# A change to a kernel

A Trainium2 kernel in Tile. Each change is traced through the code before it is run; then its result is given, and at the end why.

## The inputs

From the reference program:

~~~python
D_MODEL = 1024
BATCH = 1
SEQ = 256
DEPTH = 1
MIX_WIDTH = D_MODEL
HEAD_DIM = 64
A_WIDTH = D_MODEL // 4
B_WIDTH = D_MODEL // 2
C_WIDTH = D_MODEL // 4
A_HEADS = A_WIDTH // HEAD_DIM
B_HEADS = B_WIDTH // HEAD_DIM
C_GROUPS = C_WIDTH // HEAD_DIM
IN_COLS = 2 * A_WIDTH + 3 * B_WIDTH + 2 * C_WIDTH
CHUNK = 128
MOBA_BLOCK = 256
MOBA_TOPK = 3
Q_BLK = 64
CONV_WIDTH = 31
MEM_LEN = 256
X_HEADS = 4
X_HEAD_DIM = D_MODEL // X_HEADS
D_FF = 4 * D_MODEL
EPS = 1e-6
DEPTH_2 = 2
N_MIXERS = 3
GRID_W = 64
Q_BLOCK = 128
D_FF_2 = 2816
FFN_RES = 0.5
DIFF_HEAD_DIM = 64
DIFF_HEADS = D_MODEL // (2 * DIFF_HEAD_DIM)
ROPE_THETA = 500000.0
ROPE_DIMS = DIFF_HEAD_DIM // 4
NA_HEAD_DIM = 64
NA_HEADS = D_MODEL // NA_HEAD_DIM
NA_WIN_H = 8
NA_WIN_W = 16
GQA_HEAD_DIM = 64
GQA_Q_HEADS = D_MODEL // GQA_HEAD_DIM
GQA_KV_HEADS = GQA_Q_HEADS // 4
AXIAL_THETA = 10000.0
N_A = len(range(0, DEPTH_2, N_MIXERS))
N_B = len(range(1, DEPTH_2, N_MIXERS))
_drawn_inputs = setup_inputs
def setup_inputs(seed=0):
    out = dict(first_inputs(seed))
    for name, value in second_inputs(seed + 1).items():
        if name != "x":
            out[name + "_2"] = value
    return out
def setup_inputs(seed=0):
    import zlib
    import numpy as np
    out = dict(_drawn_inputs(seed))
    spreads = {}
    factors = {'gate_ln_g': 10.465,
     'gate_ln_b': 21.841,
     'b_s': 16.519,
     'conv_gn_b': 12.221,
     'na_rpb_2': 5.675,
     'b_dw': 3.172,
     'conv_gn_g': 2.922,
     'diff_lambda_2': 2.835}
    for name, (base, spread) in spreads.items():
        noise = np.random.default_rng([zlib.crc32(name.encode()), seed]).standard_normal(out[name].shape)
        drawn = base * np.exp(spread * noise) if base else spread * noise
        out[name] = __import__('jax').numpy.asarray(drawn.astype(out[name].dtype))
    for name, factor in factors.items():
        out[name] = (out[name] * factor).astype(out[name].dtype)
    return out
~~~

## The kernel

This version passes the check below. Parts that the changes do not touch are left out, as marked.

~~~python
import math
from contextlib import ExitStack, contextmanager
import numpy as np
import concourse.bass as bass
import concourse.tile as tile
from concourse import mybir
F32 = mybir.dt.float32
F32R = mybir.dt.float32r
AF = mybir.ActivationFunctionType
ALU = mybir.AluOpType
AX = mybir.AxisListType
SEQ = 256
D = 1024
KT = 8
EPS = 1e-6
BIG = 1e30
LAM_INIT = 0.8 - 0.6 * math.exp(-0.3 * 0)
LATE = 300
SIDE_TAPS = 6
PHASES = ["mix", "cross", "rffn", "s00", "diff", "s01", "s10", "na", "s11"]
GAINS = {
    "mix": (("pre_mix_g", 0), ("post_mix_g", 0), 1.0),
    "cross": (("pre_x_g", 0), ("post_x_g", 0), 1.0),
    "rffn": (("pre_ffn_g", 0), ("post_ffn_g", 0), 1.0),
    "s00": (("norm_g_2", 0, 0), ("norm_g_2", 0, 1), 0.5),
    "diff": (("norm_g_2", 0, 2), ("norm_g_2", 0, 3), 1.0),
    "s01": (("norm_g_2", 0, 4), ("norm_g_2", 0, 5), 0.5),
    "s10": (("norm_g_2", 1, 0), ("norm_g_2", 1, 1), 0.5),
    "na": (("norm_g_2", 1, 2), ("norm_g_2", 1, 3), 1.0),
    "s11": (("norm_g_2", 1, 4), ("norm_g_2", 1, 5), 0.5),
}
GAIN_ROWS = [("mem_g", 0)] + [GAINS[p][j] for p in PHASES for j in (0, 1)]
SWIGLU = {
    "s00": ("ffn1_wg_2", "ffn1_wu_2", "ffn1_wd_2", 0),
    "s01": ("ffn2_wg_2", "ffn2_wu_2", "ffn2_wd_2", 0),
    "s10": ("ffn1_wg_2", "ffn1_wu_2", "ffn1_wd_2", 1),
    "s11": ("ffn2_wg_2", "ffn2_wu_2", "ffn2_wd_2", 1),
}
def rows(name, k, c0=0, n=1024, idx=0):
    return ((name, idx, k, c0, n),)
def cols(name, c0, idx=0):
    return tuple((name, idx, k, c0, 128) for k in range(KT))
class Slots:
    def __init__(self, pool, name, n):
        self.pool, self.name = pool, name
        self.free = [f"{name}{i}" for i in range(n)]
        self.held = {}
        self.low = n
        self.count = 0
    def get(self, shape, dtype=F32):
        tag = self.free.pop(0)
        self.low = min(self.low, len(self.free))
        self.count += 1
        t = self.pool.tile(shape, dtype, name=f"{tag}_{self.count}", tag=tag, bufs=1)
        self.held[id(t)] = (t, tag)
        return t
    def put(self, *ts):
        for t in ts:
            self.free.append(self.held.pop(id(t))[1])
class Kernel:
    def __init__(self, ctx, tc, aps, specs, out, phases):
        self.tc, self.nc, self.aps, self.out = tc, tc.nc, aps, out
        self.specs, self.phases = specs, phases
        nc = self.nc
        con = ctx.enter_context(tc.tile_pool(name="con", bufs=1))
        big = ctx.enter_context(tc.tile_pool(name="big", bufs=1))
        psum = ctx.enter_context(tc.tile_pool(name="psum", bufs=1, space=bass.MemoryType.PSUM))
        self.con = con
        self.stat = ctx.enter_context(tc.tile_pool(name="stat", bufs=12))
        self.RAW = Slots(big, "raw", 4)
        self.WHL = Slots(big, "whl", 11)
        self.L = Slots(big, "big", 6)
        self.S = Slots(big, "sml", 19)
        self.B = Slots(psum, "bank", 8)
        self.x = con.tile([128, 2, D], F32, name="x")
        self.ident = con.tile([128, 128], F32, name="ident")
        self.mhalf = con.tile([128, 16], F32, name="mhalf")
        nc.vector.memset(self.mhalf, -0.5)
        self.klo = [con.tile([128, 2, SEQ], F32R, name=f"klo{i}") for i in range(3)]
        for t in self.klo:
            nc.gpsimd.memset(t[64:128, 0].bitcast(F32), 0.0)
            nc.gpsimd.memset(t[0:64, 1].bitcast(F32), 0.0)
        self.n_klo = 0
        self.n_dma = self.n_split = self.n_use = 0
        self.ready = {}
        self.flip = 0
        self.bg = []
        self.pend = None
        self.half_done = []
    def w_dma(self, most=1 << 30):
        while self.n_dma < min(len(self.specs), most) and self.RAW.free:
            t = self.RAW.get([128, 1024])
            self.nc.sync.dma_start(out=t, in_=self.aps["w"][self.n_dma])
            self.ready[self.n_dma] = t
            self.n_dma += 1
    def w_hi(self, n=1):
        for _ in range(n):
            i = self.n_split
            if i >= self.n_dma or not self.WHL.free:
                return
            raw = self.ready[i]
            t = self.WHL.get([128, 2, 1024], F32R)
            with self.later_by(LATE):
                self.nc.scalar.activation(out=t[:, 0], in_=raw, func=AF.Copy)
            self.half_done.append((i, raw, t))
            self.n_split += 1
    def w_lo(self):
        for i, raw, t in self.half_done:
            with self.later_by(LATE):
                self.nc.vector.tensor_sub(out=t[:, 1], in0=raw, in1=t[:, 0].bitcast(F32))
            self.RAW.put(raw)
            self.ready[i] = t
        self.half_done = []
        self.w_dma()
    @contextmanager
    def later_by(self, n):
        was = self.tc.cur_priority
        self.tc.cur_priority = was + n
        yield
        self.tc.cur_priority = was + 1
    def pump(self, n=1):
        for _ in range(n):
            self.w_hi()
            self.w_lo()
        self.background(3)
    def background(self, n):
        for _ in range(min(n, len(self.bg))):
            self.bg.pop(0)()
    def W(self, spec):
        assert self.specs[self.n_use] == spec, (self.n_use, self.specs[self.n_use], spec)
        self.w_lo()
        self.w_dma()
        while self.n_split <= self.n_use:
            was = self.n_split
            self.w_hi()
            self.w_lo()
            assert self.n_split > was, "no room for a weight piece"
        t = self.ready.pop(self.n_use)
        self.n_use += 1
        return t
    def done(self, p):
        self.WHL.put(p)
        self.pump(2 if len(self.WHL.free) > 2 else 1)
    def st(self, n=1):
        return self.stat.tile([128, 16], F32, name="st", tag="st")[:, :n]
    def mm3(self, out, ah, al, bh, bl, first, last):
        mm = self.nc.tensor.matmul
        mm(out, lhsT=ah, rhs=bh, start=first, stop=False)
        mm(out, lhsT=ah, rhs=bl, start=False, stop=False)
        mm(out, lhsT=al, rhs=bh, start=False, stop=last)
    def hilo(self, hi, lo, src):
        self.nc.scalar.activation(out=hi, in_=src, func=AF.Copy)
        self.nc.vector.tensor_sub(out=lo, in0=src, in1=hi.bitcast(F32))
    def table(self, func):
        self.nc.scalar.activation(out=self.st(), in_=self.mhalf[:, 0:1], func=func)
    def evac(self, out, src):
        self.flip ^= 1
        if self.flip:
            self.nc.scalar.activation(out=out, in_=src, func=AF.Copy)
        else:
            self.nc.vector.tensor_copy(out=out, in_=src)
    def rsqrt(self, out, ms, scale=None):
        n = ms.shape[-1]
        t = self.st(n)
        if scale is None:
            self.nc.gpsimd.tensor_scalar(out=t, in0=ms, scalar1=EPS, scalar2=None, op0=ALU.add)
        else:
            self.nc.gpsimd.tensor_scalar(
                out=t, in0=ms, scalar1=scale, scalar2=EPS, op0=ALU.mult, op1=ALU.add
            )
        self.nc.gpsimd.tensor_tensor(out=out, in0=t, in1=self.mhalf[:, :n], op=ALU.pow)
    def rsqrt2(self, out, a, b):
        t = self.st()
        self.nc.gpsimd.tensor_scalar(
            out=t, in0=a, scalar1=b, scalar2=EPS, op0=ALU.add, op1=ALU.add
        )
        self.nc.gpsimd.tensor_tensor(out=out, in0=t, in1=self.mhalf[:, :1], op=ALU.pow)
    def load_gain(self, row):
        g = []
        for j in range(2):
            t = self.S.get([128, 512])
            self.nc.sync.dma_start(out=t, in_=self.aps["gains"][GAIN_ROWS.index(row), :, 512 * j : 512 * j + 512])
            g.append(t)
        return g
    def gains_for(self, ph):
        i = self.phases.index(ph)
        self.post_g = self.load_gain(GAINS[ph][1])
        self.pre_g = self.load_gain(GAINS[self.phases[i + 1]][0]) if i + 1 < len(self.phases) else None
    def pre_vec(self, half, ss, gain, src=None):
        nc = self.nc
        src = self.x if src is None else src
        r = self.st()
        self.rsqrt2(r, ss[:, 0:1], ss[:, 1:2])
        h = []
        for j in range(2):
# ... lines 196 to 199 left out
            )
            h.append(t)
        return h
    def squares(self, half, src=None):
        src = self.x if src is None else src
        ss = self.st(2)
        junk = self.S.get([128, 512])
        for j in range(2):
            self.nc.scalar.activation(
                out=junk, in_=src[:, half, 512 * j : 512 * j + 512], func=AF.Square,
                scale=1.0 / 32, accum_out=ss[:, j : j + 1],
            )
        self.S.put(junk)
        return ss
    def chain(self, half, acc, factor, dst):
        nc = self.nc
        ss, s2 = self.st(2), self.st(2)
        r = self.st()
        yg = []
        for j in range(2):
            t = self.S.get([128, 512])
            yg.append(t)
            junk = self.S.get([128, 512])
            nc.scalar.activation(
                out=junk, in_=acc[j], func=AF.Square, scale=1.0 / 32, accum_out=ss[:, j : j + 1]
            )
            nc.vector.scalar_tensor_tensor(
# ... lines 227 to 234 left out
        for j in range(2):
            xs = self.x[:, half, 512 * j : 512 * j + 512]
            nc.vector.scalar_tensor_tensor(
                out=xs, in0=yg[j], scalar=r, in1=xs, op0=ALU.mult, op1=ALU.add
            )
            if self.pre_g is None:
                nc.sync.dma_start(
                    out=self.out[128 * half : 128 * half + 128, 512 * j : 512 * j + 512], in_=xs
                )
            else:
                nc.scalar.activation(
                    out=yg[j], in_=xs, func=AF.Square, scale=1.0 / 32, accum_out=s2[:, j : j + 1]
                )
        self.S.put(*yg)
        if half:
            self.S.put(*self.post_g)
        self.w_lo()
        if self.pre_g is None:
            return
        yield
# ... lines 255 to 257 left out
        yield
        if not dst:
            dst.extend(self.new_feat())
        for j in range(2):
# ... lines 262 to 264 left out
    def to_feat(self, half, h, dst):
        for j in range(2):
            self.feat4(half, h[j], dst[j])
        self.S.put(*h)
    def feat4(self, half, src, dst, n=4, k0=0):
        b = self.B.get([128, 512])
        for c in range(n):
            self.nc.tensor.transpose(b[:, 128 * c : 128 * c + 128], src[:, 128 * c : 128 * c + 128], self.ident)
        s = b[:, : 128 * n].rearrange("p (k t) -> p k t", k=n)
        sl = slice(128 * half, 128 * half + 128)
        self.hilo(dst[:, k0 : k0 + n, 0, sl], dst[:, k0 : k0 + n, 1, sl], s)
        self.B.put(b)
    def feat_both(self, src, dst, n, k0):
        b = self.B.get([128, 512])
        for c in range(n):
            for half in range(2):
                o = 256 * c + 128 * half
                self.nc.tensor.transpose(b[:, o : o + 128], src(half)[:, 128 * c : 128 * c + 128], self.ident)
        s = b[:, : 256 * n].rearrange("p (k t) -> p k t", k=n)
        self.hilo(dst[:, k0 : k0 + n, 0], dst[:, k0 : k0 + n, 1], s)
        self.B.put(b)
    def new_feat(self):
        return [self.L.get([128, 4, 2, SEQ], F32R) for _ in range(2)]
    def kt(self, ft, k, half=None):
        t = ft[k // 4]
        sl = slice(0, SEQ) if half is None else slice(128 * half, 128 * half + 128)
        return t[:, k % 4, 0, sl], t[:, k % 4, 1, sl]
    def tok_piece(self, acc, lhs, p, first, last):
        for j in range(2):
            self.tok_half(acc, lhs, p, j, first, last)
    def tok_half(self, acc, lhs, p, j, first, last):
        c = slice(512 * j, 512 * j + 512)
        self.mm3(acc[j], lhs[0], lhs[1], p[:, 0, c], p[:, 1, c], first, last)
    def feat_cols(self, out, p, ft):
        for k in range(KT):
            c = slice(128 * k, 128 * k + 128)
            xh, xl = self.kt(ft, k)
            self.mm3(out, p[:, 0, c], p[:, 1, c], xh, xl, k == 0, k == KT - 1)
    def feat_wide(self, out, p, ft):
        mm = self.nc.tensor.matmul
        for k in range(KT):
            c = slice(128 * k, 128 * k + 128)
            x = ft[k // 4][:, k % 4].rearrange("p a t -> p (a t)")
            if k < KT - 1:
                mm(out, lhsT=p[:, 0, c], rhs=x, start=k == 0, stop=False)
            mm(out[:, :SEQ], lhsT=p[:, 1, c], rhs=x[:, :SEQ], start=False, stop=False)
            if k == KT - 1:
                mm(out, lhsT=p[:, 0, c], rhs=x, start=False, stop=True)
    def add_parts(self, out, b):
        self.nc.scalar.activation(out=out, in_=b[:, SEQ:], func=AF.Copy)
        self.nc.vector.tensor_tensor(out=out, in0=out, in1=b[:, :SEQ], op=ALU.add)
        self.B.put(b)
    def piece_pass(self, acc, x, p, part, first, last):
        for j in range(2):
            c = slice(512 * j, 512 * j + 512)
            self.nc.tensor.matmul(acc[j], lhsT=x, rhs=p[:, part, c], start=first, stop=last)
    def xstage(self, ft, specs, each, mid=None, early=None):
        ps = []
        for half in range(2):
# ... lines 324 to 343 left out
    def step(self):
        if self.pend is not None:
            next(self.pend, None)
# ... lines 347 to 359 left out
        for n, (first, lhs, get, after) in enumerate(lag1):
# ... lines 361 to 374 left out
    def later(self, spec):
        cell = []
        def get():
            if not cell:
                cell.append(self.W(spec))
            return cell[0]
        return get
    def ffn(self, ph, ft):
# ... lines 383 to 395 left out
        plan, LAG = self.ffn_plan(nf, nch, relu)
        hid = {}
        tok = {}
        def hid_of(f):
            if f // 4 not in hid:
                hid[f // 4] = self.L.get([128, 4, 2, SEQ], F32R)
            return hid[f // 4]
        def each(half, b):
            ts = []
            if relu:
# ... lines 406 to 418 left out
        def chunk(half):
            for j, t in enumerate(tok[half]):
                self.feat4(half, t, hid_of(4 * j))
                self.S.put(t)
# ... lines 423 to 469 left out
    def hk(self, hid, f, half):
        t = hid[f // 4]
        sl = slice(128 * half, 128 * half + 128)
        return t[:, f % 4, 0, sl], t[:, f % 4, 1, sl]
    @staticmethod
    def ffn_plan(nf, nch, relu):
        LAG = 7
        step = 2 if relu else 1
        ups = [list(range(f, f + step)) for f in range(nch, nf, step)]
        plan, d = [], 0
# ... lines 480 to 490 left out
        rest = list(range(d, total))
        if rest:
            plan.append(([], rest))
        return plan, LAG
    def values(self, ft, specs, mid=None):
        v = self.L.get([128, 2, D])
        def each(half, acc):
            for j in range(2):
                self.evac(v[:, half, 512 * j : 512 * j + 512], acc[j])
            self.B.put(*acc)
        self.xstage(ft, specs, each, mid)
        return v
    def value_parts(self, ft, specs, mid=None):
        v = [self.L.get([128, 2, D], F32R) for _ in range(2)]
        def each(half, acc):
            for j in range(2):
                c = slice(512 * j, 512 * j + 512)
                self.hilo(v[0][:, half, c], v[1][:, half, c], acc[j])
            self.B.put(*acc)
        self.xstage(ft, specs, each, mid)
        return v
    def scale_rows(self, e, sm, r):
        self.nc.vector.reciprocal(out=r, in_=sm)
        for half in range(2):
            self.nc.vector.tensor_scalar(
                out=e[:, half], in0=e[:, half], scalar1=r[:, half : half + 1], scalar2=None, op0=ALU.mult
            )
    def turn_parts(self, e):
        b = self.B.get([128, 512])
        for kt in range(2):
            for half in range(2):
                c = 256 * kt + 128 * half
                self.nc.tensor.transpose(b[:, c : c + 128], e[:, half, 128 * kt : 128 * kt + 128], self.ident)
        self.S.put(e)
        t = [self.S.get([128, 512], F32R) for _ in range(2)]
        self.hilo(t[0], t[1], b)
        self.B.put(b)
        return t
    def weigh(self, out, v, t, c):
        for kt in range(2):
            q = slice(256 * kt, 256 * kt + 256)
            self.mm3(out, v[0][:, kt, c], v[1][:, kt, c], t[0][:, q], t[1][:, q], kt == 0, kt == 1)
    def qk_parts(self, qsrc, ksrc, scale):
# ... lines 534 to 550 left out
        return q, k, kl
    def qk_product(self, out, parts, x, c):
        q, k, kl = parts
        n = out.shape[-1]
        self.nc.tensor.matmul(out, lhsT=q[:, x, c], rhs=k[:, x, 0:n], start=True, stop=False)
        self.nc.tensor.matmul(out, lhsT=q[:, x, c], rhs=kl[:, x, 0:n], start=False, stop=True)
    def hilo_scaled(self, hi, lo, src, scale):
        self.nc.scalar.activation(out=hi, in_=src, func=AF.Copy, scale=scale)
        self.nc.vector.scalar_tensor_tensor(
            out=lo, in0=src, scalar=scale, in1=hi.bitcast(F32), op0=ALU.mult, op1=ALU.subtract
        )
    def turn(self, e):
        b = self.B.get([128, 512])
        for kt in range(2):
            for half in range(2):
                c = 256 * kt + 128 * half
                self.nc.tensor.transpose(b[:, c : c + 128], e[:, half, 128 * kt : 128 * kt + 128], self.ident)
        self.S.put(e)
        t = self.S.get([128, 512])
        self.evac(t, b)
        self.B.put(b)
        return t
    def out_items(self, name, ot, idx=0):
        items = []
        for k in range(KT):
            get = self.later(rows(name, k, idx=idx))
            after = (lambda k=k: self.L.put(ot[k // 4])) if k % 4 == 3 else None
            items.append((k == 0, lambda half, k=k: self.kt(ot, k, half), get, after))
        return items
    def out_part(self, acc, items):
        for first, lhs, get, _ in items:
            self.tok_piece(acc, lhs(0), get(), first, False)
            self.pump()
    def out_rest(self, acc, items):
        for first, lhs, get, after in items:
            self.tok_piece(acc, lhs(1), get(), first, False)
            self.WHL.put(get())
            if after is not None:
                after()
            self.pump()
    def new_acc(self):
        return [self.B.get([128, 512]) for _ in range(2)]
    def na(self, ft):
        nc = self.nc
        NH = 16
# ... lines 596 to 598 left out
        def load_bias(h):
            if h < NH:
                t = self.S.get([128, 2, SEQ])
                nc.sync.dma_start(out=t, in_=self.aps["na_bias"][h])
                bias[h] = t
        pb = {}
        def proj(j, part):
            if j >= NH // 2:
                return
            if part == 0:
                pb[j] = self.B.get([128, 512])
            p = self.W(cols(w, 1024 * part + 128 * j))
            self.feat_cols(pb[j][:, 256 * part : 256 * part + 256], p, ft)
            if part == 1:
                b = pb.pop(j)
                qk[j] = self.qk_parts(b[:, 0:SEQ], b[:, SEQ:], 0.125)
                self.B.put(b)
            self.done(p)
# ... lines 617 to 655 left out
        items = self.out_items("na_w_out_2", ot)
        acc = None
        def mid():
            load_bias(0)
            proj(0, 0)
            proj(0, 1)
            load_bias(1)
            self.table(AF.Exp)
# ... lines 664 to 684 left out
    def diff(self, ft):
        nc = self.nc
        NH = 8
        w = "diff_w_in_2"
        CT = self.S.get([128, 2, SEQ])
        ST = self.S.get([128, 2, SEQ])
# ... lines 691 to 695 left out
        def proj(h, part):
# ... lines 697 to 716 left out
            self.done(p)
        def parts(h):
            t = qk[h]
            qk[h] = self.qk_parts(t[:, 0:SEQ], t[:, SEQ:], 1.0)
            self.S.put(t)
# ... lines 722 to 780 left out
        def normalise(h):
            b, r, f, t = av.pop(h)
            nc.vector.tensor_tensor(out=f, in0=f, in1=r, op=ALU.mult)
            for half in range(2):
                nc.vector.scalar_tensor_tensor(
                    out=t[:, half], in0=b[:, half, 0:128], scalar=f[:, half : half + 1], in1=sg,
                    op0=ALU.mult, op1=ALU.mult,
                )
            self.B.put(b)
            o[h] = t
        def turn_o(h):
            if ot[h // 4] is None:
                ot[h // 4] = self.L.get([128, 4, 2, SEQ], F32R)
            t = o.pop(h)
            self.feat_both(lambda half: t[:, half], ot[h // 4], 1, h % 4)
            self.S.put(t)
        items = self.out_items("diff_w_out_2", ot)
        acc = None
        def consts():
            for t, n in ((CT, "rope_c"), (ST, "rope_s"), (lv, "lam"), (sg, "subln")):
                nc.sync.dma_start(out=t, in_=self.aps[n])
            nc.vector.tensor_tensor(out=lv[:, 0::2], in0=lv[:, 0::2], in1=lv[:, 1::2], op=ALU.mult)
            nc.vector.tensor_reduce(out=neglam[:, 0:2], in_=lv[:, 0::2], axis=AX.X, op=ALU.add)
            nc.scalar.activation(out=neglam[:, 0:2], in_=neglam[:, 0:2], func=AF.Exp)
            nc.vector.tensor_sub(out=neglam[:, 2:3], in0=neglam[:, 1:2], in1=neglam[:, 0:1])
            nc.vector.tensor_scalar(out=neglam[:, 3:4], in0=neglam[:, 2:3], scalar1=-LAM_INIT, scalar2=None, op0=ALU.add)
            nc.vector.tensor_scalar(out=sg, in0=sg, scalar1=1.0 - LAM_INIT, scalar2=None, op0=ALU.mult)
            self.S.put(lv)
        neglam = self.con.tile([128, 4], F32, name="neglam")
        def mid():
            consts()
            proj(0, 0)
            proj(0, 1)
# ... lines 814 to 853 left out
    def mem_load(self):
        self.mem = self.L.get([128, 2, D])
        self.nc.sync.dma_start(out=self.mem, in_=self.aps["mem"].rearrange("(h p) d -> p h d", p=128))
        self.mem_g = self.load_gain(("mem_g", 0))
# ... lines 858 to 897 left out
    def cross(self, ft):
        nc = self.nc
        NH = 4
# ... lines 901 to 951 left out
        def value_half(h):
            vp[h] = [self.S.get([128, 2, 256], F32R) for _ in range(2)]
            self.hilo(vp[h][0], vp[h][1], v[:, :, 256 * h : 256 * h + 256])
        def apply(h):
            b = self.B.get([128, 2, SEQ])
            t, w = pt.pop(h), vp.pop(h)
            for dt in range(2):
                self.weigh(b[:, dt], w, t, slice(128 * dt, 128 * dt + 128))
            self.S.put(*t, *w)
            if ot[h // 2] is None:
                ot[h // 2] = self.L.get([128, 4, 2, SEQ], F32R)
            k = slice(2 * (h % 2), 2 * (h % 2) + 2)
            self.hilo(ot[h // 2][:, k, 0], ot[h // 2][:, k, 1], b)
            self.B.put(b)
        items = self.out_items("w_xo", ot)
# ... lines 967 to 997 left out
    def mix(self, ft):
        nc = self.nc
        NH = 8
        S = self.S
# ... lines 1002 to 1005 left out
        bst = self.con.tile([128, 4], F32, name="bst")
        dw = self.con.tile([128, 2, 32], F32, name="dw")
        vt, zg, vn = {}, {}, {}
        y = self.L.get([128, 2, D])
        def consts(*pairs):
            for t, n in pairs:
                nc.sync.dma_start(out=t, in_=self.aps[n])
        def each(half, acc):
            z = S.get([128, 512])
            nc.scalar.activation(out=z, in_=acc[0], func=AF.Gelu)
# ... lines 1016 to 1050 left out
        side = S.get([128, 2, SEQ])
        pads = []
        def mid():
            glu(0)
            self.mem_load()
        def early():
            consts((lng, "gate_ln"), (dw, "dw"), (bst, "b_st"), (wst, "w_st"), (tri, "tri"))
        def tap(ct, j):
            src = pads[ct][:, j : j + SEQ]
            if j > SIDE_TAPS:
                nc.vector.scalar_tensor_tensor(
                    out=cv[:, ct], in0=src, scalar=dw[:, ct, j : j + 1], in1=cv[:, ct],
                    op0=ALU.mult, op1=ALU.add,
                )
            else:
                nc.vector.tensor_scalar(
                    out=cv[:, ct], in0=src, scalar1=dw[:, ct, j : j + 1], scalar2=dw[:, ct, 31:32],
                    op0=ALU.mult, op1=ALU.add,
                )
# ... lines 1070 to 1092 left out
        def side_tap(_, j):
            t = S.get([128, 2, SEQ]) if j else side
            for ct in range(2):
                nc.scalar.activation(
                    out=t[:, ct], in_=pads[ct][:, j : j + SEQ], func=AF.Copy, scale=dw[:, ct, j : j + 1]
                )
            if j:
                nc.gpsimd.tensor_tensor(out=side, in0=side, in1=t, op=ALU.add)
                S.put(t)
# ... lines 1102 to 1133 left out
        def load_bias(h):
            if h < NH:
                t = S.get([128, 384])
                nc.sync.dma_start(out=t, in_=self.aps["alibi"][h])
                bias[h] = t
        def proj(j, part):
            if j >= NH // 2:
                return
            if part == 0:
                pb[j] = self.B.get([128, 512])
            p = self.W(cols("w_in", 512 + 512 * part + 128 * j))
            self.feat_cols(pb[j][:, 256 * part : 256 * part + 256], p, ft)
            if part == 1:
                b = pb.pop(j)
                qk[j] = self.qk_parts(b[:, 0:SEQ], b[:, SEQ:], -0.125)
                self.B.put(b)
            self.done(p)
        span = (slice(0, 128), slice(128, 384))
        prod = (slice(0, 128), slice(256, 512))
# ... lines 1153 to 1178 left out
        def turn(h):
            e = e_t.pop(h)
            b = self.B.get([128, 512])
            for c in range(3):
                nc.tensor.transpose(b[:, 128 * c : 128 * c + 128], e[:, 128 * c : 128 * c + 128], self.ident)
            S.put(e)
            t = S.get([128, 384])
            self.evac(t, b[:, 0:384])
            self.B.put(b)
            pt[h] = t
        def apply(h):
            if h % 4 == 0:
                av[h // 4] = self.B.get([128, 512])
            t = pt.pop(h)
            for c, (half, kt) in enumerate(((0, 0), (1, 0), (1, 1))):
                o = 256 * half + 64 * (h % 4)
                nc.tensor.matmul(
                    av[h // 4][:, o : o + 64], lhsT=t[:, 128 * c : 128 * c + 128],
                    rhs=vt[kt][:, 64 * h : 64 * h + 64], start=c < 2, stop=c != 1,
                )
            S.put(t)
        def normalise(g):
            r = self.st(8)
            nc.vector.reciprocal(out=r, in_=sums.pop(g))
            b = av.pop(g)
            for half in range(2):
                nc.vector.tensor_tensor(
                    out=y[:, half, 256 + 256 * g : 512 + 256 * g].rearrange("p (h d) -> p h d", h=4),
                    in0=b[:, 256 * half : 256 * half + 256].rearrange("p (h d) -> p h d", h=4),
                    in1=r[:, 4 * half : 4 * half + 4].unsqueeze(2).to_broadcast([128, 4, 64]),
                    op=ALU.mult,
                )
            self.B.put(b)
        ot = [None, None]
        items = self.out_items("w_out", ot)
# ... lines 1214 to 1260 left out
        ot[1] = self.L.get([128, 4, 2, SEQ], F32R)
        self.feat_both(lambda half: y[:, half, 512:768], ot[1], 2, 0)
        self.out_part(acc[0], items[4:6])
        for half in range(2):
# ... lines 1265 to 1269 left out
    def mem_pieces(j):
        return [
            (("w_xkv", 0, 2 * q, 1024 + 512 * j, 512), ("w_xkv", 0, 2 * q + 1, 1024 + 512 * j, 512))
            for q in range(4)
        ]
    @staticmethod
    def stream(phases):
        s = []
        for ph in phases:
            if ph == "rffn":
                s += [rows("w_ff1", k) for k in range(KT)]
                plan, LAG = Kernel.ffn_plan(32, 8, True)
                for ups, downs in plan:
                    s += [cols("w_ff1", 128 * f) for f in ups]
                    s += [rows("w_ff2", f) for f in downs]
                s += [rows("w_ff2", f) for f in range(32 - LAG, 32)]
            elif ph in SWIGLU:
                wg, wu, wd, i = SWIGLU[ph]
                s += [((wg, i, k, 0, 512), (wu, i, k, 0, 512)) for k in range(KT)]
                plan, LAG = Kernel.ffn_plan(22, 4, False)
                for ups, downs in plan:
                    for f in ups:
                        s += [cols(wg, 128 * f, i), cols(wu, 128 * f, i)]
                    s += [rows(wd, f, idx=i) for f in downs]
                s += [rows(wd, f, idx=i) for f in range(22 - LAG, 22)]
            elif ph in ("na", "diff"):
                w = ph + "_w_in_2"
                s += [rows(w, k, 2048) for k in range(KT)]
                for j in range(8):
                    s += [cols(w, 128 * j), cols(w, 1024 + 128 * j)]
                s += [rows(ph + "_w_out_2", k) for k in range(KT)]
            elif ph == "cross":
                if "mix" not in phases:
                    s += Kernel.mem_pieces(0) + Kernel.mem_pieces(1)
                q = [[cols("w_xq", 256 * h + 128 * d) for d in range(2)] for h in range(4)]
                k = [[cols("w_xkv", 256 * h + 128 * d) for d in range(2)] for h in range(4)]
                s += k[0] + k[1] + q[0] + k[2] + q[1] + k[3] + q[2] + q[3]
                s += [rows("w_xo", k) for k in range(KT)]
            else:
                s += [(("w_in", 0, k, 0, 512), ("w_in", 0, k, 1536, 512)) for k in range(KT)]
                for ct in range(2):
                    s += [cols("w_in", 2048 + 128 * ct), cols("w_in", 2304 + 128 * ct)]
                for j in range(4):
                    s += [cols("w_in", 512 + 128 * j), cols("w_in", 1024 + 128 * j)]
                s += Kernel.mem_pieces(0) + Kernel.mem_pieces(1)
                s += [rows("w_out", k) for k in range(KT)]
        return s
    def run(self):
        nc = self.nc
        def load_x(half):
            for j in range(2):
                c = slice(512 * j, 512 * j + 512)
                nc.sync.dma_start(
                    out=self.x[:, half, c], in_=self.aps["x"][128 * half : 128 * half + 128, c]
                )
        load_x(0)
        nc.sync.dma_start(out=self.ident, in_=self.aps["ident"])
        g = self.load_gain(GAINS[self.phases[0]][0])
        self.w_dma(3)
        load_x(1)
        self.w_dma()
        ft = self.new_feat()
        h0 = self.pre_vec(0, self.squares(0), g)
        self.pump()
        self.to_feat(0, h0, ft)
        def rest():
            h1 = self.pre_vec(1, self.squares(1), g)
            self.S.put(*g)
            yield
            for j in range(2):
                self.feat4(1, h1[j], ft[j])
                self.S.put(h1[j])
                yield
        self.pend = rest()
        self.mt = None
        for ph in self.phases:
            ft = self.ffn(ph, ft) if ph == "rffn" or ph in SWIGLU else getattr(self, ph)(ft)
def arrays_for(inputs, phases):
    a = {k: np.asarray(v) for k, v in inputs.items()}
    specs = Kernel.stream(phases)
    w = np.empty((len(specs), 128, 1024), np.float32)
    for i, blocks in enumerate(specs):
        c = 0
        for name, idx, k, c0, n in blocks:
            w[i, :, c : c + n] = a[name][idx, 128 * k : 128 * k + 128, c0 : c0 + n]
            c += n
    gains = np.empty((len(GAIN_ROWS), 128, D), np.float32)
    for i, (name, *idx) in enumerate(GAIN_ROWS):
        gains[i] = a[name][tuple(idx)][None, :]
    arr = {
        "x": np.ascontiguousarray(a["x"][0]),
        "w": w,
        "gains": gains,
        "ident": np.eye(128, dtype=np.float32),
    }
    rep = lambda t: np.ascontiguousarray(np.broadcast_to(t, (128,) + t.shape))
    if "cross" in phases or "mix" in phases:
        arr["mem"] = np.ascontiguousarray(a["mem"][0])
    if "mix" in phases:
# ... lines 1369 to 1372 left out
        arr["tri"] = np.ascontiguousarray(
            np.broadcast_to(np.triu(np.ones((128, 128), np.float32))[:, None], (128, 4, 128))
        )
        taps = np.concatenate([a["w_dw"][0], a["b_dw"]], axis=0)
        arr["dw"] = np.ascontiguousarray(taps.reshape(32, 2, 128).transpose(2, 1, 0))
        arr["alibi"] = alibi_const()
    if "diff" in phases:
        arr["rope_c"], arr["rope_s"] = rope_const()
        arr["lam"] = rep(a["diff_lambda_2"][0])
        arr["subln"] = rep(a["diff_subln_2"][0])
    if "na" in phases:
        arr["na_bias"] = window_bias(a["na_rpb_2"][0])
    return specs, arr
def alibi_const():
    t = np.arange(128)
    b = np.empty((8, 128, 384), np.float32)
    for h in range(8):
        slope = 2.0 ** -(h + 1)
        for half, sl in ((0, slice(0, 128)), (1, slice(128, 384))):
            keys = np.arange(128 * half + 128)
            dist = (t + 128 * half)[:, None] - keys[None, :]
            b[h, :, sl] = np.where(dist >= 0, slope * dist, BIG)
    return b
def rope_const():
    inv = np.float32(500000.0) ** (-np.arange(0, 16, 2, dtype=np.float32) / np.float32(16))
    ang = np.arange(SEQ, dtype=np.float32)[None, :] * inv.astype(np.float32)[:, None]
    c = np.ones((64, SEQ), np.float64)
    s = np.zeros((64, SEQ), np.float64)
    c[0:8] = c[8:16] = np.cos(ang.astype(np.float64))
    s[8:16] = np.sin(ang.astype(np.float64))
    s[0:8] = -s[8:16]
    out = []
    for t in (c, s):
        t = np.concatenate([t, t], axis=0).astype(np.float32)
        out.append(np.ascontiguousarray(np.stack([t * np.float32(0.125), t], axis=1)))
    return out
def window_bias(rpb):
    kh, kw, gw = 8, 16, 64
    tok = np.arange(SEQ)
    r, c = tok // gw, tok % gw
    start = np.clip(c - kw // 2, 0, gw - kw)
    dr = r[None, :] - r[:, None] + kh - 1
    dc = c[None, :] - c[:, None] + kw - 1
    ok = (c[None, :] >= start[:, None]) & (c[None, :] < start[:, None] + kw)
    t = np.where(ok, rpb[:, dr, np.where(ok, dc, 0)], np.float32(-BIG))
    return np.ascontiguousarray(t.reshape(-1, 2, 128, SEQ).transpose(0, 2, 1, 3))
def build(tc, aps, specs, out, phases):
    with ExitStack() as ctx:
        k = Kernel(ctx, tc, aps, specs, out, phases)
        k.run()
        return k
def kernel(**inputs):
    import concourse.bacc as bacc
    from concourse.bass_utils import run_bass_kernel_spmd
    specs, arr = arrays_for(inputs, PHASES)
    nc = bacc.Bacc("TRN2", target_bir_lowering=False, num_devices=1)
    aps = {
        k: nc.dram_tensor(f"in_{k}", v.shape, mybir.dt.from_np(v.dtype), kind="ExternalInput").ap()
        for k, v in arr.items()
    }
    out = nc.dram_tensor("out_x", (SEQ, D), F32, kind="ExternalOutput").ap()
    with tile.TileContext(nc) as tc:
        build(tc, aps, specs, out, PHASES)
    r = run_bass_kernel_spmd(nc, [{f"in_{k}": v for k, v in arr.items()}], core_ids=[0])
    return r.results[0]["out_x"].reshape(1, SEQ, D)
~~~

## The check

Each version is built for the chip and then run in the instruction-level simulator with its race detector on. The run must end, and the outputs must be finite and agree with the reference within bounds. A version can fail by a data race, a semaphore race, a deadlock, NaN or inf, wrong values, a read of memory that it has not written, or a refusal by the build. The simulator fills memory that was never written with NaN and refuses most reads of bytes that still belong to an earlier tile. Tile gives a tile its slot at its first write; tiles of one tag take their slots in the order in which the code first writes them, while other ready work may be reordered; a deadlock over slots is found when the kernel is built.

## Change 1, to the kernel above

~~~diff
--- before.py
+++ after.py
@@ -40,33 +40,253 @@
     return ((name, idx, k, c0, n),)
 def cols(name, c0, idx=0):
     return tuple((name, idx, k, c0, 128) for k in range(KT))
+class View:
+    def __init__(self, tile, parts, ids, steps):
+        self.tile, self.parts, self.ids, self.steps = tile, parts, ids, steps
+    @property
+    def shape(self):
+        return [self.parts[1] - self.parts[0], *self.ids.shape]
+    def _with(self, parts, ids, name, *a, **k):
+        return View(self.tile, parts, ids, self.steps + ((name, a, k),))
+    def __getitem__(self, idx):
+        idx = idx if isinstance(idx, tuple) else (idx,)
+        lo, hi, _ = idx[0].indices(self.parts[1] - self.parts[0])
+        p = (self.parts[0] + lo, self.parts[0] + hi)
+        return self._with(p, self.ids[idx[1:]], "__getitem__", idx)
+    def rearrange(self, how, **sizes):
+        left, right = (side.split() for side in how.replace("(", " ( ").replace(")", " ) ").split("->"))
+        def groups(side):
+            out, inside = [], None
+            for w in side:
+                if w == "(":
+                    inside = []
+                elif w == ")":
+                    out.append(inside)
+                    inside = None
+                elif inside is not None:
+                    inside.append(w)
+                else:
+                    out.append([w])
+            return out[1:]
+        known = dict(sizes)
+        for g, n in zip(groups(left), self.ids.shape):
+            rest = [w for w in g if w not in known]
+            if rest:
+                known[rest[0]] = n // math.prod(known[w] for w in g if w in known)
+        shape = [math.prod(known[w] for w in g) for g in groups(right)]
+        return self._with(self.parts, self.ids.reshape(shape), "rearrange", how, **sizes)
+    def bitcast(self, dtype):
+        return self._with(self.parts, self.ids, "bitcast", dtype)
+    def unsqueeze(self, axis):
+        return self._with(self.parts, np.expand_dims(self.ids, axis - 1), "unsqueeze", axis)
+    def to_broadcast(self, shape):
+        return self._with(self.parts, np.broadcast_to(self.ids, shape[1:]), "to_broadcast", shape)
+    def real(self):
+        v = self.tile.real()
+        for name, a, k in self.steps:
+            v = getattr(v, name)(*a, **k)
+        return v
+    def cells(self):
+        cols = np.unique(self.ids // 64).tolist()
+        return [(p, c) for p in range(self.parts[0] // 32, (self.parts[1] + 31) // 32) for c in cols]
+class Tile:
+    def __init__(self, make, shape, before=None, psum=False):
+        self.make, self.before, self.psum = make, before, psum
+        self.made = self.closed = None
+        self.users, self.prior = [], []
+        self.last = {}
+        ids = np.arange(math.prod(shape[1:])).reshape(shape[1:])
+        self.view = View(self, (0, shape[0]), ids, ())
+    def real(self):
+        if self.made is None:
+            self.made = self.make()
+        return self.made
+class Step:
+    def __init__(self, n, engine, call, args, kw):
+        self.n, self.engine, self.call, self.args, self.kw = n, engine, call, args, kw
+        self.rank = n
+        self.preds = set()
+        self.succs = []
+        self.start = self.end = None
+class Engine:
+    def __init__(self, plan, name, nc):
+        self.plan, self.name, self.nc = plan, name, nc
+    def __getattr__(self, op):
+        def record(*args, **kw):
+            return self.plan.add(self.name, op, getattr(self.nc, op), args, kw)
+        return record
+class Plan:
+    COST = {"ACT": (165, 0.87), "DVE": (155, 1.04), "POOL": (150, 2.25)}
+    SEEN = {"PE": 60, "ACT": 38, "DVE": 38, "POOL": 90, "SP": 30}
+    OVERLAP = {"ACT": 105, "DVE": 85, "POOL": 0}
+    BYTES_PER_NS = 270.0
+    LANDING = 1750
+    TABLES = {"Exp": 1, "Silu": 2, "Gelu": 3, "Sigmoid": 4}
+    def __init__(self, nc):
+        self.steps = []
+        self.offset = 0
+        for attr, name in (("tensor", "PE"), ("scalar", "ACT"), ("vector", "DVE"), ("gpsimd", "POOL"), ("sync", "SP")):
+            setattr(self, attr, Engine(self, name, getattr(nc, attr)))
+    def add(self, engine, op, call, args, kw):
+        s = Step(len(self.steps), engine, call, args, kw)
+        s.op = op
+        s.rank += self.offset
+        if op in ("matmul", "transpose", "memset", "stream_shuffle"):
+            outs, ins = [args[0]], list(args[1:]) + list(kw.values())
+        else:
+            outs = [kw[k] for k in ("out", "accum_out") if k in kw]
+            ins = list(args) + [v for k, v in kw.items() if k not in ("out", "accum_out")]
+        outs = [v for v in outs if isinstance(v, View)]
+        ins = [v for v in ins if isinstance(v, View)]
+        s.size = max([v.ids.size for v in outs + ins] or [0])
+        s.psum = any(v.tile.psum for v in ins)
+        s.sbuf2 = sum(not v.tile.psum and v.ids.size > 64 for v in ins) > 1
+        s.rows = outs[0].shape[0] if outs else 128
+        for v in outs + ins:
+            t = v.tile
+            while t.before is not None:
+                t.prior = t.prior + t.before.users
+                t.before = t.before.before
+            if any(c not in t.last for c in v.cells()):
+                s.preds.update(t.prior)
+        for views, write in ((ins, False), (outs, True)):
+            for v in views:
+                for c in v.cells():
+                    w, rs = v.tile.last.get(c, (None, []))
+                    if w is not None:
+                        s.preds.add(w)
+                    if write:
+                        s.preds.update(rs)
+                        v.tile.last[c] = (s, [])
+                    else:
+                        v.tile.last[c] = (w, rs + [s])
+                if not v.tile.users or v.tile.users[-1] is not s:
+                    v.tile.users.append(s)
+        if engine == "PE":
+            bank = outs[0].tile
+            if kw.get("start", True) and bank.closed is not None:
+                s.preds.add(bank.closed)
+            bank.closed = s
+        s.preds.discard(s)
+        self.steps.append(s)
+    def cost(self, s):
+        if s.engine == "PE":
+            n = s.args[0].ids.size
+            if s.op == "transpose":
+                return 110
+            x = s.kw["rhs"]
+            wide = x.tile.dtype == F32 or any(k == "bitcast" and a[0] == F32 for k, a, _ in x.steps)
+            return 2 * max(n * 0.833 + 10, 108) if wide else max(n / 2.4 + 13.4, 110)
+        fixed, each = self.COST[s.engine]
+        d = fixed + each * s.size
+        if s.engine == "ACT" and "accum_out" in s.kw:
+            d += 190
+        if s.op in ("tensor_scalar", "tensor_copy") and s.engine == "DVE" and not s.psum:
+            d = 110 + 0.9 * s.size
+        if s.engine == "POOL" and s.kw.get("op") == ALU.pow:
+            d = 450 + 130 * s.size
+        return d
+    def order(self):
+        import heapq
+        for s in self.steps:
+            s.left = len(s.preds)
+            s.ready = 0.0
+            for p in s.preds:
+                p.succs.append(s)
+        free = dict.fromkeys(self.SEEN, 0.0)
+        soon = {e: [] for e in free}
+        now = {e: [] for e in free}
+        queue = 0.0
+        table = None
+        for s in self.steps:
+            if not s.left:
+                heapq.heappush(soon[s.engine], (0.0, s.rank, s.n))
+        done = 0
+        while done < len(self.steps):
+            best = None
+            for e in free:
+                if now[e]:
+                    t = free[e]
+                elif soon[e]:
+                    t = max(free[e], soon[e][0][0])
+                else:
+                    continue
+                if best is None or t < best[0]:
+                    best = (t, e)
+            t, e = best
+            while soon[e] and soon[e][0][0] <= t:
+                _, rank, n = heapq.heappop(soon[e])
+                heapq.heappush(now[e], (rank, n))
+            s = self.steps[heapq.heappop(now[e])[1]]
+            s.start = t
+            if e == "SP":
+                size = s.kw["out"].ids.size * s.rows * 4 if isinstance(s.kw["out"], View) else 1 << 18
+                free[e] = t + 430
+                queue = max(queue, t + 430) + size / self.BYTES_PER_NS
+                s.end = queue + self.LANDING
+            else:
+                d = self.cost(s)
+                if e == "ACT":
+                    f = self.TABLES.get(getattr(s.kw["func"], "name", str(s.kw["func"]).split(".")[-1]))
+                    if f is not None and f != table:
+                        d += 1290
+                        table = f
+                s.end = t + d
+                free[e] = s.end - self.OVERLAP.get(e, 0)
+                if e == "PE":
+                    s.end += 163
+            for q in s.succs:
+                at = free[e] if q.engine == e and e == "PE" else s.end + self.SEEN[q.engine]
+                q.ready = max(q.ready, at)
+                q.left -= 1
+                if not q.left:
+                    heapq.heappush(soon[q.engine], (q.ready, q.rank, q.n))
+            done += 1
+    def issue(self):
+        self.order()
+        real = lambda v: v.real() if isinstance(v, View) else v
+        print('plan', max(s.end for s in self.steps))
+        for s in sorted(self.steps, key=lambda s: (s.start, s.n)):
+            s.call(*[real(v) for v in s.args], **{k: real(v) for k, v in s.kw.items()})
+class Fixed:
+    def __init__(self, pool):
+        self.pool = pool
+    def tile(self, shape, dtype, name):
+        t = Tile(lambda: self.pool.tile(shape, dtype, name=name), shape)
+        t.dtype = dtype
+        return t.view
 class Slots:
     def __init__(self, pool, name, n):
         self.pool, self.name = pool, name
         self.free = [f"{name}{i}" for i in range(n)]
         self.held = {}
+        self.last = {}
         self.low = n
         self.count = 0
     def get(self, shape, dtype=F32):
         tag = self.free.pop(0)
         self.low = min(self.low, len(self.free))
         self.count += 1
-        t = self.pool.tile(shape, dtype, name=f"{tag}_{self.count}", tag=tag, bufs=1)
-        self.held[id(t)] = (t, tag)
-        return t
+        make = lambda n=self.count: self.pool.tile(shape, dtype, name=f"{tag}_{n}", tag=tag, bufs=1)
+        t = Tile(make, shape, self.last.get(tag), self.name == "bank")
+        t.dtype = dtype
+        self.last[tag] = t
+        self.held[id(t.view)] = (t.view, tag)
+        return t.view
     def put(self, *ts):
         for t in ts:
             self.free.append(self.held.pop(id(t))[1])
 class Kernel:
     def __init__(self, ctx, tc, aps, specs, out, phases):
-        self.tc, self.nc, self.aps, self.out = tc, tc.nc, aps, out
+        self.nc, self.aps, self.out = Plan(tc.nc), aps, out
         self.specs, self.phases = specs, phases
         nc = self.nc
         con = ctx.enter_context(tc.tile_pool(name="con", bufs=1))
         big = ctx.enter_context(tc.tile_pool(name="big", bufs=1))
         psum = ctx.enter_context(tc.tile_pool(name="psum", bufs=1, space=bass.MemoryType.PSUM))
-        self.con = con
-        self.stat = ctx.enter_context(tc.tile_pool(name="stat", bufs=12))
+        self.con = Fixed(con)
+        con = self.con
+        self.stat = Slots(big, "st", 28)
         self.RAW = Slots(big, "raw", 4)
         self.WHL = Slots(big, "whl", 11)
         self.L = Slots(big, "big", 6)
@@ -114,10 +334,10 @@
         self.w_dma()
     @contextmanager
     def later_by(self, n):
-        was = self.tc.cur_priority
-        self.tc.cur_priority = was + n
+        was = self.nc.offset
+        self.nc.offset = was + n
         yield
-        self.tc.cur_priority = was + 1
+        self.nc.offset = was
     def pump(self, n=1):
         for _ in range(n):
             self.w_hi()
@@ -142,7 +362,9 @@
         self.WHL.put(p)
         self.pump(2 if len(self.WHL.free) > 2 else 1)
     def st(self, n=1):
-        return self.stat.tile([128, 16], F32, name="st", tag="st")[:, :n]
+        t = self.stat.get([128, 8])
+        self.stat.put(t)
+        return t[:, :n]
     def mm3(self, out, ah, al, bh, bl, first, last):
         mm = self.nc.tensor.matmul
         mm(out, lhsT=ah, rhs=bh, start=first, stop=False)
@@ -1419,7 +1641,10 @@
 def build(tc, aps, specs, out, phases):
     with ExitStack() as ctx:
         k = Kernel(ctx, tc, aps, specs, out, phases)
+        E = mybir.EngineType
         k.run()
+        with tc.manual_schedule(engines={E.PE, E.Activation, E.DVE, E.Pool, E.SP}):
+            k.nc.issue()
         return k
 def kernel(**inputs):
     import concourse.bacc as bacc
~~~

### Trace

1. The diff, hunk by hunk.
   - New classes `View`, `Tile`, `Step`, `Engine`, `Plan` and `Fixed` record each instruction, derive predecessors, order the steps by a cost model and issue them later.
   - `Slots.get` makes a lazy `Tile` that links to the previous tile of its tag. `self.nc` becomes a `Plan`. Constants go through `Fixed`.
   - `stat` changes from a pool of 12 bufs of [128,16] to 28 tags `st0`..`st27` of [128,8] in pool `big`.
   - `later_by` moves an offset on the plan.
   - `st` gets a slot and puts it back at once.
   - `build` wraps `k.nc.issue()` in `tc.manual_schedule(...)` over five engines.

2. Do views rebuild the same access patterns? `t[64:128, 0].bitcast(F32)` on klo records steps `__getitem__` with `(slice(64,128), 0)`, then `bitcast`. `real()` replays them on the made tile. `parts` becomes (64,128) and `ids[(0,)]` has 256 entries, so the cells are partition blocks 2 and 3, columns 0 to 3. The other memset, `t[0:64, 1]`, covers blocks 0 and 1, columns 4 to 7. Both are correct.
   For `b[:, :512].rearrange("p (k t) -> p k t", k=4)`, `groups(left)` drops `p` and leaves [[k,t]], `known` becomes k=4, t=128, and the shape is (4,128). The keyword `k=4` goes into `**k` of `_with`, which is legal Python. `unsqueeze(2)` on a (4,) id array gives (4,1), and the broadcast gives (4,64), as normalise needs.

3. Are all operands classified? Matmul, transpose and memset take `args[0]` as output; the printed calls pass it positionally. Every other printed call uses `out=` and perhaps `accum_out=`. Scalar pointers such as `scalar=r`, `scalar1=b` and `scale=dw[...]` are keyword Views and fall into `ins`. In-place calls add the step to its own predecessors, and `s.preds.discard(s)` removes it. DRAM operands are not Views; output DMAs write disjoint halves and columns, so no DRAM order is lost.

4. Does the plan keep RAW, WAR and WAW? A read adds the cell's writer; a write adds the writer and all readers, then resets the entry to `(s, [])`. Later accessors reach the older ones through that writer. Cells are 32 partitions by 64 elements, coarser than any view, so overlaps are never missed. An accumulating matmul counts as a write and stays after its predecessor in the same columns.

5. Can a `start` clear another group's bits? The Trainium skill's PSUM page says a first matmul clears bits over the whole bank in the written quadrants. In `proj`, part 0 fills columns 0:256 and part 1 fills 256:512. Part 1's first matmul has start=True and takes `bank.closed`, the last PE step of part 0, whose accumulation is a chain. In mix's `apply`, for c=0,1,2 the starts are True, True, False: c=1 depends on c=0, c=2 on c=1 through its columns, and the next head's c=0 on c=2. `feat_wide` has one full-width start and everything else shares its columns. Group order holds.

6. Can a slot be overwritten early? Take tag `raw0`: piece 0 is DMA-written, read by the ACT copy and the DVE subtract, then put. The next tile of that tag has `before` set to the first. At its DMA, all cells are new, so `prior` (the DMA, copy and subtract) enters preds. Tiles with partial first writes, such as a bank under four transposes, add `prior` for each untouched cell. A predecessor tile never used is walked through by the `while` loop. This also keeps first writes of one tag in tag order at issue, so lazy `make` calls come in that order.

7. Is `st` unsafe because it is put before use? `free` is FIFO with 28 entries, so call 1 gets `st0`, call 28 gets `st27`, and call 29 gets `st0` again. An old user recorded after the new tile's first touch would escape `prior`. The earlier pool had 12 slots under one tag; printed lifetimes, such as `ss`, `s2` and `r` in `chain`, are a few calls long. Call count and first-write count can differ slightly when a tile is requested early, but 28 is more than twice the old 12 slots. The longest visible holder is `sums`, popped per group of four heads; `score` is left out in part.

8. Does [128,8] hold every request? Printed widths are 1, 2 and 8 (`self.st(8)` in normalise), and `rsqrt` uses `mhalf[:, :n]`, still 16 wide. Widths in the omitted lines of gmlp and conv_norm cannot be seen.

9. Space, in bytes per partition. raw 4×4096=16384; whl 11×8192=90112; big 6×8192=49152; sml 19×2048=38912; x 8192; ident 512; mhalf 64; klo 6144; dw 256; bst and neglam 32 each after padding. The sum is 209792. The old stat, 12×64=768, gave 210560; the new one, 28×32=896, gives 209792+896=210688. The SBUF page gives about 208 KiB, leaving about 2,100. Growth is 128 bytes. PSUM stays at 8 banks.

10. Does the issue order risk a deadlock? Every predecessor has a lower record number, so the graph is acyclic. A successor is ready no earlier than `free["PE"]` after the predecessor, or `s.end + SEEN`, both strictly beyond its start. Sorting by `(start, n)` is therefore a topological order, and each engine's stream is a subsequence of it. Slot releases point to already issued steps. Semaphores and same-bank waits still come from the access tracking at issue, so estimated times need not be true.

11. Do the scheduler's own calls stand? Heap entries end in unique integers. PE cost uses `s.kw["rhs"]`, given by name in every printed matmul; ACT uses `s.kw["func"]`, given by every printed activation. `dtype` is set on every tile. `self.tc` has gone, and its only printed user, `later_by`, was rewritten. The `manual_schedule` call names five engines covering all recorded ones.

12. Weighing. No printed line loses a hazard or produces a cycle. The riskiest new access is the reuse of an `st` slot returned before its first write; the 28-deep FIFO together with `s.preds.update(t.prior)` closes it. Residual doubt lies with unseen operand forms and widths in the omitted lines. The forecast is that the version passes.

Verdict before the run: it passes the check (chance of passing: 80 in 100).

### Result

The version passed the check.

## Why change 1 passed

A near version deadlocked:

~~~text
DeadlockException: Deadlock detected!
Tile sml5_42_519 (needed by I-520, InstActivation from kernel.py::242) is waiting for a slot of tag 'sml5' of pool 'big' (bufs=1); all of that tag's slots are held by sml5_6_116.
Tile raw3_20_579 (needed by I-580, InstDMACopy from kernel.py::242) is waiting for a slot of tag 'raw3' of pool 'big' (bufs=1); all of that tag's slots are held by raw3_16_424.
If the tiles on a line above must be live at the same time, raise bufs= for their tag or give some of them another tag.
  line 1651, in kernel: with tile.TileContext(nc) as tc:
~~~

From that version to this one:

~~~diff
--- before.py
+++ after.py
@@ -93,6 +93,6 @@
     def __init__(self, make, shape, before=None, psum=False):
         self.make, self.before, self.psum = make, before, psum
-        self.made = None
-        self.users = []
+        self.made = self.closed = None
+        self.users, self.prior = [], []
         self.last = {}
         ids = np.arange(math.prod(shape[1:])).reshape(shape[1:])
@@ -146,6 +146,8 @@
             t = v.tile
             while t.before is not None:
-                s.preds.update(t.before.users)
+                t.prior = t.prior + t.before.users
                 t.before = t.before.before
+            if any(c not in t.last for c in v.cells()):
+                s.preds.update(t.prior)
         for views, write in ((ins, False), (outs, True)):
             for v in views:
@@ -161,4 +163,9 @@
                 if not v.tile.users or v.tile.users[-1] is not s:
                     v.tile.users.append(s)
+        if engine == "PE":
+            bank = outs[0].tile
+            if kw.get("start", True) and bank.closed is not None:
+                s.preds.add(bank.closed)
+            bank.closed = s
         s.preds.discard(s)
         self.steps.append(s)
@@ -239,4 +246,5 @@
         self.order()
         real = lambda v: v.real() if isinstance(v, View) else v
+        print('plan', max(s.end for s in self.steps))
         for s in sorted(self.steps, key=lambda s: (s.start, s.n)):
             s.call(*[real(v) for v in s.args], **{k: real(v) for k, v in s.kw.items()})
~~~

The weakest place is a tile whose first writes come in parts. Tile gives a slot at the first issued write, and `manual_schedule` fixes the issue order on each engine, so the plan is safe when every possible first write follows all users of the tag's previous tile.

The near version ran `s.preds.update(t.before.users)` inside the loop that then clears `before`. Only the first recorded step on the new tile got those edges. A second write to other cells, as in `side_tap`, which writes `t[:, ct]` for two values of `ct`, had no edge to the old tile and could be planned before its last users. The fixed stream then asked for the slot too early. This matches the message: `sml5_42_519` waits at an `InstActivation` while `sml5_6_116` holds the slot. Which pair of writes it was is not named. A `raw` tile is written whole by one DMA, so the `raw3` line is likely a consequence, its old readers stuck behind the first wait.

This version keeps `t.prior` and adds it for every step with `any(c not in t.last for c in v.cells())`. A write to touched cells inherits the order through `last`. The slot rule comes from the stated check; the missing edges come from the code. The `bank.closed` lines guard PSUM group order and are not what the message shows; their absence alone is not run.

The trace in hindsight. The forecast was right. Step 6 decided it: prior users are added for each untouched cell, with partial first writes named. Step 10 added the acyclic issue order. Step 12 ranked the returned `st` slot as riskiest, while the near run failed on an `sml` tag.

Step 4 is false in "coarser than any view": a [128, 512] view spans 8 column cells times 4 partition blocks, 32 cells; coverage comes from `np.unique(self.ids // 64)` and the block range. The space sum recounts to 210688, with about 2,100 left.

Steps 7 and 8 rested partly on left-out lines, and step 11 left `manual_schedule` open. The pass settles these for the build and the simulator; nothing here was run on a chip.

To carry over. To carry over: when a recorder reorders instructions, `manual_schedule` fixes the issue order on each engine, and tiles that share the one slot of a `bufs=1` tag are created at issue, check that every write that could be the new tile's first, including a second partial write to other cells, depends on all users of the tag's previous tile.
